# A change to a kernel

A Trainium2 kernel in raw Bass. Each change is traced through the code before it is run; then its result is given, and at the end why.

## The inputs

From the reference program:

~~~python
D_MODEL = 1024
BATCH = 1
SEQ = 256
DEPTH = 2
GRID_W = 64
CTX_LEN = 256
N_MIXERS = 3
MOD_CHUNKS = 6
NORM_EPS = 1e-6
SGU_CHUNK = 128
SGU_WIDTH = 2 * D_MODEL
SGU_GROUPS = 8
SGU_GROUP_DIM = SGU_WIDTH // SGU_GROUPS
POOL_WINDOWS = (2, 4, 8, 16)
POOL_WIDTH = D_MODEL
POOL_GROUPS = len(POOL_WINDOWS)
POOL_GROUP_DIM = POOL_WIDTH // POOL_GROUPS
HEAD_DIM = 128
N_Q_HEADS = D_MODEL // HEAD_DIM
N_KV_HEADS = 2
Q_PER_KV = N_Q_HEADS // N_KV_HEADS
AXIS_DIM = HEAD_DIM // 2
ROPE_THETA = 10000.0
ATTN_BLOCK = 128
PEER_HEADS = 8
PEER_KEYS = 128
PEER_EXPERTS = PEER_KEYS * PEER_KEYS
PEER_TOPK = 16
PEER_QDIM = 256
PEER_HALF = PEER_QDIM // 2
PEER_CHUNK = 128
kernel_name = 'hybrid_diffusion_sgu_pool_gqa_peer'
_drawn_inputs = setup_inputs
def setup_inputs(seed: int = 0) -> dict:
    key = jax.random.key(seed)
    ks = iter(jax.random.split(key, 32))
    def nrm(shape, scale):
        return jax.random.normal(next(ks), shape, jnp.float32) * scale
    d = D_MODEL
    n_sgu = len(range(0, DEPTH, N_MIXERS))
    n_pool = len(range(1, DEPTH, N_MIXERS))
    n_attn = len(range(2, DEPTH, N_MIXERS))
    qkv_w = (N_Q_HEADS + 2 * N_KV_HEADS) * HEAD_DIM
    return {
        'x': nrm((BATCH, SEQ, d), 1.0),
        'c': nrm((BATCH, d), 1.0),
        'ctx': nrm((BATCH, CTX_LEN, d), 1.0),
        'c_ctx': nrm((d,), 1.0),
        'ada_w': nrm((DEPTH, d, MOD_CHUNKS * d), 0.5 * d ** -0.5),
        'ada_b': nrm((DEPTH, MOD_CHUNKS * d), 0.02),
        'norm1_g': 1.0 + nrm((DEPTH, d), 0.05),
        'norm2_g': 1.0 + nrm((DEPTH, d), 0.05),
        'sgu_w_in': nrm((n_sgu, d, 2 * SGU_WIDTH), d ** -0.5),
        'sgu_v_gain': 1.0 + nrm((n_sgu, SGU_WIDTH), 0.05),
        'sgu_w_s': nrm((n_sgu, SGU_GROUPS, SGU_CHUNK, SGU_CHUNK), SGU_CHUNK ** -0.5),
        'sgu_b_s': 1.0 + nrm((n_sgu, SGU_GROUPS, SGU_CHUNK), 0.05),
        'sgu_w_out': nrm((n_sgu, SGU_WIDTH, d), SGU_WIDTH ** -0.5),
        'pool_w_in': nrm((n_pool, d, POOL_WIDTH), d ** -0.5),
        'pool_w_grp': nrm((n_pool, POOL_GROUPS, POOL_GROUP_DIM, POOL_GROUP_DIM), POOL_GROUP_DIM ** -0.5),
        'pool_scale': 1.0 + nrm((n_pool, POOL_WIDTH), 0.05),
        'pool_w_out': nrm((n_pool, POOL_WIDTH, d), POOL_WIDTH ** -0.5),
        'attn_w_qkv': nrm((n_attn, d, qkv_w), d ** -0.5),
        'attn_q_gain': 1.0 + nrm((n_attn, HEAD_DIM), 0.05),
        'attn_k_gain': 1.0 + nrm((n_attn, HEAD_DIM), 0.05),
        'attn_w_o': nrm((n_attn, N_Q_HEADS * HEAD_DIM, d), (N_Q_HEADS * HEAD_DIM) ** -0.5),
        'peer_w_q': nrm((DEPTH, d, PEER_HEADS * PEER_QDIM), d ** -0.5),
        'peer_k1': nrm((DEPTH, PEER_HEADS, PEER_KEYS, PEER_HALF), PEER_HALF ** -0.5),
        'peer_k2': nrm((DEPTH, PEER_HEADS, PEER_KEYS, PEER_HALF), PEER_HALF ** -0.5),
        'peer_u': nrm((DEPTH, PEER_EXPERTS, d), d ** -0.5),
        'peer_v': nrm((DEPTH, PEER_EXPERTS, d), PEER_HEADS ** -0.5),
        'final_gain': 1.0 + nrm((d,), 0.05),
    }
def setup_inputs(seed=0):
    import zlib
    import numpy as np
    out = dict(_drawn_inputs(seed))
    spreads = {}
    factors = {'norm2_g': 2.966, 'sgu_v_gain': 4.01, 'sgu_b_s': 4.168, 'pool_scale': 4.04}
    for name, (base, spread) in spreads.items():
        noise = np.random.default_rng([zlib.crc32(name.encode()), seed]).standard_normal(out[name].shape)
        drawn = base * np.exp(spread * noise) if base else spread * noise
        out[name] = __import__('jax').numpy.asarray(drawn.astype(out[name].dtype))
    for name, factor in factors.items():
        out[name] = (out[name] * factor).astype(out[name].dtype)
    return out
~~~

## The kernel

This version passes the check below. Parts that the changes do not touch are left out, as marked.

~~~python
from contextlib import ExitStack
import concourse.bass as bass
import numpy as np
from concourse import mybir
P = 128
D = 1024
KT = D // P
T = 256
TT = T // P
LAYERS = 2
CHUNKS = 6
EPS = 1e-6
# ... lines 13 to 18 left out
HK = HEADS * TOPK
# ... lines 20 to 22 left out
RAW = 4
BANKS = 4
HALF = 512
# ... lines 26 to 32 left out
BASE = {}
# ... lines 34 to 37 left out
def build(nc, xt_d, c_d, ada_d, adab_d, n1_d, n2_d, fg_d, w_in_d, vg_d, ws_d, bs_d, w_out_d, p_in_d, p_grp_d,
# ... lines 39 to 50 left out
    with ctx:
        def sb(name, shape, dt=fp32, at=None):
            return (at or ctx).enter_context(nc.sbuf_tensor(name, shape, dt))
        def sem(name):
            return ctx.enter_context(nc.semaphore(name))
        XT = sb("XT", [P, KT, T])
        with ExitStack() as one:
            raw = [sb(f"raw{s}", [P, KT * P], at=one) for s in range(RAW)]
        wL = [sb(f"wL{s}", [P, KT * P], f32r) for s in range(RAW)]
        wH = [sb(f"wH{s}", [P, KT * P], f32r) for s in range(RAW)]
# ... lines 61 to 90 left out
        gs = sb("gs", [P, 5, KT])
        eps = sb("eps", [P, 1])
        mean_w = sb("mean_w", [P, P])
# ... lines 94 to 104 left out
        with ExitStack() as mix:
# ... lines 106 to 109 left out
            sq = sb("sq", [P, KT, T], at=mix)
# ... lines 111 to 120 left out
        front_raw = []
        for under, count in ((64, 4), (88, 2), (104, 2)):
            with ExitStack() as fr:
                sb(f"under_front{under}", [P, under * T], at=fr)
                front_raw += [sb(f"front_raw{under}_{x}", [P, D], at=fr) for x in range(count)]
        front_raw.append(ada_f[0])
# ... lines 127 to 136 left out
            S = sb("S", [P, TT, 2 * HEADS, KEYS], at=tk)
# ... lines 138 to 149 left out
            R = sb("R", [P, EXP_TILES, T], at=rr)
        with ExitStack() as oo:
            sb("under_otok", [P, 88 * T], at=oo)
            otok = sb("otok", [P, TT, D], at=oo)
        ring = [ctx.enter_context(nc.psum_tensor(f"ring{b}", [P, 512], fp32)) for b in range(BANKS)]
        O = [ctx.enter_context(nc.psum_tensor(f"O{b}", [P, 512], fp32)) for b in range(2)]
        O23 = ctx.enter_context(nc.psum_tensor("O23", [P, D], fp32))
# ... lines 157 to 163 stand in the diff
        s_silu = sem("s_silu")
        s_ada = [sem(f"s_ada{x}") for x in range(4)]
        s_gates = [sem(f"s_gates{x}") for x in range(6)]
        s_front = [sem(f"s_front{x}") for x in range(16)]
        s_half = sem("s_half")
        s_hl = sem("s_hl")
        s_sum = sem("s_sum")
# ... lines 171 to 177 left out
        s_raw = [sem(f"s_raw{x}") for x in range(RAW)]
# ... lines 179 to 183 left out
        s_pe = sem("s_pe")
# ... lines 185 to 187 left out
        s_sq = sem("s_sq")
        s_sq_half = sem("s_sq_half")
        s_ms = sem("s_ms")
        s_tot = sem("s_tot")
        s_std = sem("s_std")
        s_inv = sem("s_inv")
        s_rstd = sem("s_rstd")
        s_first_l = sem("s_first_l")
        s_unit = sem("s_unit")
# ... lines 197 to 202 stand in the diff
        s_gained = sem("s_gained")
        s_spread = sem("s_spread")
        s_hH = sem("s_hH")
        s_hin = sem("s_hin")
        s_vc = sem("s_vc")
        s_ssq = sem("s_ssq")
        s_vstd = sem("s_vstd")
# ... lines 210 to 236 left out
        def pool_bank(n):
            return (O[0], O[1], O[2], O[3], ring[2], ring[3], O[0], O[1])[n]
        def gate_bank(g, tt):
            return (ring[0], ring[1], ring[2], ring[3], O[0], O[1], O[2], O[3])[2 * g + tt]
        def score_bank(b, tt):
            return O[2 * (b % 2) + tt]
# ... lines 243 to 252 left out
        small_loads = [(n2[:, :], n2_d), (fg[:, :], fg_d), (vg[:, :], vg_d), (ps[:, :], ps_d), (bs[:, :, :], bs_d),
# ... lines 254 to 258 left out
        ADA_FRONT, ADA_U0, ADA_V0, ADA_U1 = 2 * KT, 5 * KT, 6 * KT, 11 * KT
# ... lines 260 to 268 left out
        BLOCK_GROUPS = 3
        FRONT_RAW = range(3, 12)
        def raw_count(t):
            skipped = sum(x % RAW == t % RAW for x in FRONT_RAW)
            return 16 * (t // RAW + 1) - (16 * skipped if t >= FRONT_RAW.stop else 0)
        BLOCK_TILES = 4 * BLOCK_GROUPS
# ... lines 275 to 287 left out
        for n, us in enumerate(STEP_US):
# ... lines 289 to 298 left out
        def _(sp):
            def load(src, base, i, s, first=False):
                if not first:
                    sp.wait_ge(s_pe, 4 * i + (base + s - 3))
                tile = src[s] if first else src[ds(4 * i + s, 1)]
                sp.dma_start(raw[s % RAW][:, :], tile).then_inc(s_raw[s % RAW], 16)
            def load_early(m):
                if m >= ADA_FRONT + 4:
                    sp.wait_ge(s_acc, m - 6 + 1)
                sp.dma_start(ada_m[gate_slot(m)][:, :], ada_d[m]).then_inc(s_gates[gate_slot(m)], 16)
            def load_ada(place, m):
                sp.wait_ge(s_acc, m - len(place) + 1)
                sp.dma_start(place[m % len(place)][:, :], ada_d[m]).then_inc(s_ada[m % 4], 16)
            def load_front(n):
                sp.dma_start(ada_f[n][:, :], ada_d[n // 2 + (KT, 0)[n % 2]]).then_inc(s_front[n], 16)
            def load_gate(t):
                if t in FRONT_RAW:
                    if t == FRONT_RAW[-1]:
# ... lines 317 to 352 stand in the diff
            for t in range(16):
                load(stream_dram["w_u", 0], W_U, t // 4, t % 4)
                if t in U_LOADS:
                    load_early(m)
                    m += 1
            for t in range(16):
                load(stream_dram["w_out", 0], W_OUT, t // 4, t % 4)
                if t in OUT_LOADS:
                    load_early(m)
                    m += 1
            for name, layer, tiles in STREAM[3:]:
                src, base = stream_dram[name, layer], BASE[name, layer]
                done = 0
                if name == "w_q":
                    for s in range(4):
                        load(src, base, 0, s)
                    if layer == 0:
                        sp.wait_ge(s_acc, ADA_U0)
                        sp.dma_start(keys[:, 0], k1_d[0]).then_inc(s_keys, 16)
                        sp.dma_start(keys[:, 1], k2_d[0]).then_inc(s_keys, 16)
                        sp.wait_ge(s_mixed, SGU_FT)
                    else:
                        sp.wait_ge(s_pooled, PG)
                    sp.wait_ge(s_raw[0], raw_count(base))
                    sp.dma_start(spare[:, :], src[4]).then_inc(s_raw[0], 16)
                    for s in range(1, 4):
                        load(src, base, 1, s)
                    done = 8
                if name == "u":
                    with sp.Fori(0, BAND // 4) as i:
                        for s in range(4):
                            load(src, base, i, s)
                    for k in range(KT):
                        for s in range(4):
                            load(src, base, BAND // 4 + k, s)
                        if k == 0:
                            sp.wait_ge(s_sel, layer + 1)
                        load_ada(ada_u, ADA_U[layer] + k)
                    done = BAND + 4 * KT
                if (name, layer) == ("v", 0):
                    with sp.Fori(0, V_LO // 4) as i:
                        for s in range(4):
                            load(src, base, i, s)
                    with sp.Fori(0, (V_HI - V_LO) // 12) as x:
                        for s in range(12):
                            load(src, base, 3 * x + V_LO // 4, s)
# ... lines 399 to 401 left out
                with sp.Fori(done // 4, tiles // 4) as i:
                    for s in range(4):
                        load(src, base, i, s)
            for p, (lo, hi) in enumerate(((0, 2), (2, 4), (4, BY_DVE))):
                sp.wait_ge(s_hf, p + 1)
                sp.dma_start(out_d[:, lo:hi, :], hf[:, lo:hi, :]).then_inc(s_out, 16)
            sp.wait_ge(s_out, 80)
        @block.gpsimd
        def _(pool):
            pool.memset(ident[:, :], 0.0).then_inc(s_const, 1)
            pool.memset(mean_w[:, :], 1.0 / D).then_inc(s_const, 1)
# ... lines 413 to 418 left out
            def low_second(base, i, s, n=1, place=None):
                pool.wait_ge(s_h, 4 * i + (base + s + 1))
                nc.gpsimd.tensor_tensor(wL[s % RAW][:, HALF:], (place or raw[s % RAW])[:, HALF:],
                                        wH[s % RAW][:, HALF:].bitcast(fp32), ALU.subtract).then_inc(s_l1, n)
            def low_early(s, n=1):
                pool.wait_ge(s_h, W_OUT + s + 1)
                for at in range(0, D, 2 * P):
                    ins = nc.gpsimd.tensor_tensor(wL[s][:, at:at + 2 * P], raw[s][:, at:at + 2 * P],
                                                  wH[s][:, at:at + 2 * P].bitcast(fp32), ALU.subtract)
                ins.then_inc(s_l1, n)
# ... lines 429 to 440 stand in the diff
                                        ALU.subtract).then_inc(s_low_p, 1)
# ... lines 442 to 449 stand in the diff
                    low_out(0, 3)
                    with pool.Fori(1, 4) as i:
                        for s in range(4):
                            low_out(i, s)
                else:
                    for s in (2, 3):
# ... lines 456 to 462 left out
                if layer == 0:
# ... lines 464 to 468 left out
                    pool.wait_ge(s_pe, BASE["v", 0] + 116)
                    pool.dma_start(keys[:, 0], k1_d[1]).then_inc(s_late, 16)
                    pool.dma_start(keys[:, 1], k2_d[1]).then_inc(s_late, 16)
            for k in range(BY_DVE, KT):
                pool.wait_ge(s_res, TT * KT * LAYERS - KT + k + 1)
                nc.gpsimd.tensor_scalar(gained[:, k - BY_DVE, :], XT[:, k, :], fg[:, k:k + 1], None, ALU.mult)\
# ... lines 475 to 477 left out
            for k in range(BY_DVE, KT):
                nc.gpsimd.tensor_tensor(hf[:, k, :], gained[:, k - BY_DVE, :], spread_out, ALU.mult).then_inc(s_hf_p, 1)
        @block.scalar
        def _(act):
            def split_high(base, i, s, place=None):
                act.wait_ge(s_raw[s % RAW], 16 * i + raw_count(base + s))
                nc.scalar.activation(wH[s % RAW][:, :], (place or raw[s % RAW])[:, :], ACT.Copy).then_inc(s_h, 1)
            def ahead(base, i, s):
                split_high(base, i, s + 3)
            def square(j):
                return nc.scalar.activation(sq[:, j, :], XT[:, j, :], ACT.Square).then_inc(s_sq, 1)
            def root(n):
                for tt in range(TT):
                    act.wait_ge(s_ms, TT * n + tt + 1)
                    nc.scalar.activation(std[:, tt:tt + 1], O[tt][:, 0:1], ACT.Sqrt, bias=eps[:, :]).then_inc(s_std, 1)
            def high_h(n, k):
                act.wait_ge(s_xn, KT * n + k + 1)
                nc.scalar.activation(hH[:, k, :], sq[:, k, :], ACT.Identity,
                                     bias=modcol(n // 2, 3 * (n % 2), k, 1)).then_inc(s_hH, 1)
            def norm(n):
                root(n)
# ... lines 499 to 503 left out
            def gated_high(f, count):
                act.wait_ge(s_gf, count)
                nc.scalar.activation(gH[:, f, :], UV[:, SGU_FT + f, :], ACT.Copy).then_inc(s_gH, 1)
            def warm():
                nc.scalar.activation(tick[:, 6:7], eps[:, :], ACT.Gelu)
            def warm_root():
                nc.scalar.activation(tick[:, 6:7], eps[:, :], ACT.Sqrt)
            for dst, src in bias_loads:
                act.dma_start(dst, src).then_inc(s_bias, 16)
            act.wait_ge(s_first, 16)
# ... lines 514 to 541 stand in the diff
            act.wait_ge(s_unit, 1)
            for g in range(4):
                front_h(2 * g)
                front_high(3 * g + 1)
                front_h(2 * g + 1)
                front_high(3 * g + 2)
                if g < 3:
                    front_high(3 * g + 3)
            act.wait_ge(s_acc, ADA_FRONT)
            for x in range(2):
                nc.scalar.activation(cond[:, x * HALF:x * HALF + HALF], O[2 + x][:, :], ACT.Copy).then_inc(s_cond, 1)
            warm()
            for layer in range(LAYERS):
                if layer == 0:
                    def tokens_out(g):
                        act.wait_ge(s_pe, (10, 11, 12, 16)[g])
                        for c in range(TT):
                            nc.scalar.activation(vtok[:, c, g * HALF:g * HALF + HALF], gate_bank(g, c)[:, :], ACT.Gelu)\
                                .then_inc(s_bank_a, 2)
                    def tokens_squared(g):
                        for c in range(TT):
                            act.wait_ge(s_bank_a, 4 + 4 * g + 2 * c + 2)
                            nc.scalar.activation((sq, hf)[c][:, 2 * g:2 * g + 2, :].rearrange("p a b -> p (a b)"),
                                                 vtok[:, c, g * HALF:g * HALF + HALF], ACT.Square,
# ... lines 566 to 577 left out
                    for t in range(16):
                        ahead(W_U, t // 4, t % 4)
                        if t == 0:
                            tokens_squared(3)
                            act.wait_ge(s_ssq, 1)
                            nc.scalar.activation(vstd[:, :], ssum[:, :], ACT.Sqrt, bias=eps[:, :], scale=1.0 / SGU_W)\
                                .then_inc(s_vstd, 1)
                        act.wait_ge(s_pe, W_U + t + 1)
# ... lines 586 to 591 left out
                    act.wait_ge(s_small, SMALL)
                    act.wait_ge(s_sv, SGU_FT)
                    for x in range(2):
                        nc.scalar.activation(O[2 + x][:, :], cond[:, x * HALF:x * HALF + HALF], ACT.Copy).then_inc(s_filled, 1)
# ... lines 596 to 606 left out
                else:
# ... lines 608 to 613 left out
                    def tile_out(j):
                        act.wait_ge(s_pe, base + j + 1)
# ... lines 616 to 657 left out
                for t in range(16):
                    if t == 1:
                        act.wait_ge(s_pe, BASE["w_q", layer] + 1)
# ... lines 661 to 663 left out
                    act.wait_ge(s_pe, BASE["w_q", layer] + t + 1)
                    if t < QUERY_NARROW:
                        nc.scalar.activation(UV[:, t, :], ring[t % 4][:, 0:T], ACT.Copy).then_inc(s_bank_a, 1)
                    else:
                        nc.scalar.activation(UV[:, t, :], ring[t % 4][:, T:2 * T], ACT.Copy).then_inc(s_query, 1)
                def experts(lo, hi):
                    with act.Fori(lo // 4, hi // 4) as i:
                        for s in range(4):
                            ahead(BASE["u", layer], i, s)
                            act.wait_ge(s_pe, 4 * i + (BASE["u", layer] + s + 1))
# ... lines 674 to 678 left out
                def search_experts(lo, hi, first=False):
                    with act.Fori(lo // 4, hi // 4) as i:
                        for s in range(4):
# ... lines 682 to 687 left out
                            act.wait_ge(s_pe, 4 * i + (BASE["u", layer] + s + 1))
# ... lines 689 to 694 left out
                for t in range(40, 44):
# ... lines 696 to 699 left out
                    act.wait_ge(s_pe, BASE["u", layer] + t + 1)
                    nc.scalar.activation(R[:, t, :], ring[t % 4][:, T:2 * T], ACT.Copy).then_inc(s_hl, 1)
# ... lines 702 to 710 left out
                def wide_experts(lo, hi):
                    with act.Fori(lo // 4, hi // 4) as i:
                        for s in range(4):
# ... lines 714 to 716 left out
                            act.wait_ge(s_pe, 4 * i + (BASE["u", layer] + BAND + s + 1))
# ... lines 718 to 725 left out
                def split_gated(i, s, first=False):
                    if not first:
                        act.wait_ge(s_pe, 4 * i + (BASE["v", layer] + s - 3))
                    nc.scalar.activation(gateH[s % 4][:, :], R[:, ds(4 * i + s, 1), :].rearrange("p a t -> p (a t)"),
                                         ACT.Copy).then_inc(s_gH2, 1)
                last = BAND // 4 - 1
                for s in range(4):
# ... lines 733 to 739 left out
                    act.wait_ge(s_pe, BASE["u", layer] + BAND + 4 * last + s + 1)
                    nc.scalar.activation(R[:, BAND + 4 * last + s, :], ring[s][:, T:2 * T], ACT.Copy).then_inc(s_hl, 1)
# ... lines 742 to 770 left out
                nc.scalar.activation(otok[:, 0, 0:512], O[0][:, :], ACT.Copy).then_inc(s_oc_a, 1)
# ... lines 772 to 775 left out
                act.wait_ge(s_pe, base + EXP_TILES)
                nc.scalar.activation(otok[:, 1, 0:512], O[2][:, :], ACT.Copy).then_inc(s_oc_a, 1)
# ... lines 778 to 785 left out
            nc.scalar.activation(spread_out, O[3][:, 0:T], ACT.Copy).then_inc(s_spread, 1)
# ... lines 787 to 790 left out
        def _(dve):
# ... lines 792 to 798 left out
            def low_first(base, i, s, n=1, place=None):
                width = D if base < W_OUT and base + 4 * i + s < W_OUT else HALF
                dve.wait_ge(s_h, 4 * i + (base + s + 1))
                nc.vector.tensor_tensor(wL[s % RAW][:, 0:width], (place or raw[s % RAW])[:, 0:width],
                                        wH[s % RAW][:, 0:width].bitcast(fp32), ALU.subtract).then_inc(s_l0, n)
            def front_low(t):
                dve.wait_ge(s_h, t + 1)
                nc.vector.tensor_tensor(wL[t % RAW][:, :], raw[t % RAW][:, :], wH[t % RAW][:, :].bitcast(fp32),
                                        ALU.subtract).then_inc(s_l0, 4)
            def low_tile(base, i, s):
                dve.wait_ge(s_h, 4 * i + (base + s + 1))
                nc.vector.tensor_tensor(wL[s % RAW][:, :], raw[s % RAW][:, :], wH[s % RAW][:, :].bitcast(fp32),
                                        ALU.subtract).then_inc(s_low, 1)
# ... lines 812 to 822 left out
            def ada_front(n):
                dve.wait_ge(s_front[n], 16)
                add_ada_psum(ada_f[n], n // 2 + (KT, 0)[n % 2])
# ... lines 826 to 828 left out
            def ada_early(m, psum=False):
                dve.wait_ge(s_gates[gate_slot(m)], 16 * ((m - ADA_FRONT + 2) // 6 + (gate_slot(m) > 1)))
# ... lines 831 to 843 left out
            def inverse_root(n):
                dve.wait_ge(s_std, TT * (n + 1))
                nc.vector.reciprocal(inv[:, :], std[:, :]).then_inc(s_inv, 1)
            def scaled(n, k):
                nc.vector.scalar_tensor_tensor(sq[:, k, :], XT[:, k, :], gs[:, n, k:k + 1], O[2][:, 0:T], ALU.mult,
                                               ALU.mult).then_inc(s_xn, 1)
            def low_h(n, k):
                dve.wait_ge(s_hH, KT * n + k + 1)
                nc.vector.scalar_tensor_tensor(hL[:, k, :], sq[:, k, :], modcol(n // 2, 3 * (n % 2), k, 1),
                                               hH[:, k, :].bitcast(fp32), ALU.add, ALU.subtract).then_inc(s_hin, 1)
            def norm(n):
# ... lines 855 to 865 left out
                for k in range(KT):
                    low_h(n, k)
# ... lines 868 to 873 left out
            def add_square(n, j):
                total = O[1][:, T:2 * T]
                if j < 2:
                    return
                dve.wait_ge(s_sq, KT * ((n + 1) // 2) + j)
                if j == 2:
                    after(step(nc.vector.tensor_tensor(total, sq[:, 0, :], sq[:, 1, :], ALU.add)))
                elif j < KT - 1:
                    after(step(nc.vector.tensor_tensor(total, total, sq[:, j - 1, :], ALU.add)))
                else:
                    nc.vector.tensor_tensor(sq[:, KT - 2, :], total, sq[:, KT - 2, :], ALU.add).then_inc(s_tot, 1)
            def residual(layer, chunk, j, bank, half=0):
                return nc.vector.scalar_tensor_tensor(XT[:, j, :], bank[:, half * T:half * T + T],
                                                      modcol(layer, chunk, j, 1), XT[:, j, :], ALU.mult, ALU.add)
# ... lines 888 to 891 left out
            def window_ready(g):
# ... lines 893 to 895 left out
                if g == PG - 1:
                    step(nc.vector.tensor_scalar(place[:, 0:P], iota_b[:, :], 0.0, None, ALU.add))
                    after(step(nc.vector.tensor_scalar(place[:, P:T], iota_b[:, :], float(P), None, ALU.add)))
                half = float(1 << g)
                after(steps[0])
                step(nc.vector.memset(window(3 + g), 0.5 / half))
                step(nc.vector.tensor_scalar(hi_t, ends(place), half, float(T), ALU.add, ALU.min))
                after(step(nc.vector.tensor_scalar(lo_t, ends(place), -half, 0.0, ALU.add, ALU.max)))
                after(step(nc.vector.tensor_tensor(hi_t, hi_t, lo_t, ALU.subtract)))
                step(nc.vector.reciprocal(ends(window(3 + g)), hi_t))
            nc.vector.memset(tick[:, 1:2], 0.0).then_inc(s_bank_v, 4)
            nc.vector.memset(tick[:, 2:3], 0.0).then_inc(s_bank_a, 4)
# ... lines 908 to 938 stand in the diff
                front_low(t)
                ada_early(m)
                m += 1
            low_first(W_U, 0, 0)
            low_first(W_U, 0, 1)
            for layer in range(LAYERS):
                if layer == 0:
                    def gate_tile(f):
                        dve.wait_ge(s_mixed, f + 1)
                        g = f // (SGU_FT // SGU_G)
                        nc.vector.scalar_tensor_tensor(
                            hf[:, f % 8, :].rearrange("p (c t) -> p c t", c=TT),
                            O[f % 4][:, 0:T].rearrange("p (c t) -> p c t", c=TT), vg[:, f:f + 1],
                            bs[:, g:g + 1, :].to_broadcast([P, TT, P]), ALU.mult, ALU.add).then_inc(s_sv, 1)
                    def gate_by(f):
                        dve.wait_ge(s_sv, f + 1)
                        dve.wait_ge(s_bank_a, 4 + SGU_FT + f + 1)
                        nc.vector.tensor_tensor(UV[:, SGU_FT + f, :], hf[:, f % 8, :], UV[:, f, :], ALU.mult)\
                            .then_inc(s_gf, 1)
                    def gated_low(f):
                        dve.wait_ge(s_gH, f + 1)
                        nc.vector.tensor_tensor(gL[:, f, :], UV[:, SGU_FT + f, :], gH[:, f, :].bitcast(fp32),
                                                ALU.subtract).then_inc(s_gL, 1)
                    for t in range(16):
# ... lines 963 to 967 left out
                        if t == 0:
                            dve.wait_ge(s_vc, 8)
                            nc.vector.tensor_reduce(ssum[:, :], ssq[:, :].rearrange("p (c f) -> p c f", c=TT), AX.X,
                                                    ALU.add).then_inc(s_ssq, 1)
                        if t == 1:
                            dve.wait_ge(s_small, SMALL)
                            dve.wait_ge(s_vstd, 1)
                            after(step(nc.vector.reciprocal(ssum[:, :], vstd[:, :])))
                            for c in range(TT):
                                nc.vector.tensor_scalar(wsn[:, c, :], ws[:, :, :].rearrange("p g t -> p (g t)"),
                                                        ssum[:, c:c + 1], None, ALU.mult).then_inc(s_vn, 1)
# ... lines 979 to 995 left out
                    for j in range(KT):
# ... lines 997 to 1004 left out
                        dve.wait_ge(s_pe, W_OUT + 4 * (j // 2) + 3 + j % 2)
# ... lines 1006 to 1008 left out
                else:
# ... lines 1010 to 1015 left out
                    def pooled_low(n):
                        dve.wait_ge(s_gH, SGU_FT + n + 1)
                        f = POOL_ORDER[n]
                        nc.vector.scalar_tensor_tensor(gL[:, n, :], pool_bank(n)[:, 0:T], ps[:, f:f + 1],
                                                       gH[:, n, :].bitcast(fp32), ALU.mult, ALU.subtract).then_inc(s_gL, 1)
                    def pool(j):
# ... lines 1022 to 1036 left out
                        nc.vector.tensor_tensor(pooled, pooled, z2[:, :, PAD:PAD + T], ALU.subtract).then_inc(s_pooled, 1)
                    def low_both(t):
# ... lines 1039 to 1042 left out
                        nc.vector.tensor_tensor(wL[s][:, HALF:], raw[s][:, HALF:], wH[s][:, HALF:].bitcast(fp32),
                                                ALU.subtract).then_inc(s_l1, 1)
# ... lines 1045 to 1061 left out
                    for j in range(KT):
# ... lines 1063 to 1068 left out
                        dve.wait_ge(s_pe, BASE["p_out", 1] + j + 1)
# ... lines 1070 to 1090 left out
                def query_sum(t):
                    dve.wait_ge(s_query, QUERY_WIDE * layer + t - QUERY_NARROW + 1)
                    nc.vector.tensor_tensor(UV[:, t, :], ring[t % 4][:, 0:T], UV[:, t, :], ALU.add).then_inc(s_query_sum, 1)
# ... lines 1094 to 1104 left out
                def topk_step(n):
# ... lines 1106 to 1127 left out
                    elif n == 41:
                        b = best[:, :, :, :].rearrange("p t h k -> p (t h) k")
                        nc.vector.tensor_tensor(ex[:, :, :, :].rearrange("p t h k -> p (t h) k"), b,
                                                b[:, :, 0:1].to_broadcast([P, TT * HEADS, TOPK]),
                                                ALU.subtract).then_inc(s_diff, 1)
# ... lines 1133 to 1140 left out
                    elif n < 68:
                        group, part = (n - 44) // 3, (n - 44) % 3
                        tt, side, hh = group // 4, group // 2 % 2, group % 2
                        half = HK // 2
# ... lines 1145 to 1178 left out
                def times_gates(i, x, odd, band):
                    dve.wait_ge(s_eq, 2 * i + ((2 * layer + band) * NGRP + x + 1))
                    gates = selG[:, ds(2 * GRP * i + GRP * x, GRP), :, :]
                    nc.vector.tensor_tensor(
                        oneA[2 * odd + x][:, :, :, :].rearrange("p t g (n two) -> p t g n two", two=2),
                        oneE[:, :, None, :].to_broadcast([P, GRP, 2, BAND]).rearrange("p t g (n two) -> p t g n two", two=2),
                        gates[:, :, :, None, :].to_broadcast([P, GRP, 2, BAND // 2, 2]), ALU.mult).then_inc(s_one, 1)
                def multiply(i, x, odd, band):
                    dve.wait_ge(s_grid, 2 * i + ((2 * layer + band) * NGRP + x + 1))
                    r = R[:, band * BAND:(band + 1) * BAND, ds(2 * GRP * i + GRP * x, GRP)]
                    nc.vector.tensor_tensor(r, (O, ring)[band][2 * odd + x][:, :].rearrange("p (t n) -> p n t", t=GRP), r,
                                            ALU.mult).then_inc(s_gated, 1)
# ... lines 1191 to 1215 left out
                def search_sum(t):
                    dve.wait_ge(s_hl, wide_before(layer, t + 1))
                    nc.vector.tensor_tensor(R[:, t, :], ring[t % 4][:, 0:T], R[:, t, :], ALU.add).then_inc(s_sum, 1)
# ... lines 1219 to 1238 left out
                def low_gated(i, s):
                    dve.wait_ge(s_gH2, 4 * i + (layer * EXP_TILES + s + 1))
                    gated = ds(4 * i + s, 1)
                    nc.vector.tensor_tensor(gateL[s % 4][:, :],
                                            R[:, gated, :].rearrange("p a t -> p (a t)"),
                                            gateH[s % 4][:, :].bitcast(fp32), ALU.subtract).then_inc(s_gL2, 1)
                def whole_sum(i, s):
                    dve.wait_ge(s_hl, 4 * i + wide_before(layer, BAND + s + 1))
                    row = R[:, ds(4 * i + (BAND + s), 1), :].rearrange("p a t -> p (a t)")
                    nc.vector.tensor_tensor(row, ring[s % 4][:, 0:T], row, ALU.add).then_inc(s_sum, 1)
# ... lines 1249 to 1321 left out
                nc.vector.tensor_copy(otok[:, 0, 512:1024], O[1][:, :]).then_inc(s_oc_v, 1)
                for tt in range(TT):
                    if tt == 1:
                        dve.wait_ge(s_pe, base + EXP_TILES)
                        nc.vector.tensor_copy(otok[:, 1, 512:1024], O[3][:, :]).then_inc(s_oc_v, 1)
# ... lines 1327 to 1337 left out
        def _(pe):
            mm = nc.tensor.matmul
            def tile_product(base, i, s, bank, xH, xL, k0=0, first=True, last=True, pairs=None, whole=None, by_pool=None):
# ... lines 1341 to 1344 left out
                for k in range(KT):
# ... lines 1346 to 1351 left out
                    a, b = wH[s % RAW][:, k * P:k * P + P], wL[s % RAW][:, k * P:k * P + P]
                    mm(bank[:, 0:T], a, xH[:, k0 + k, :], start=(first and k == 0), stop=False)
                    mm(bank[:, 0:T], a, xL[:, k0 + k, :], start=False, stop=False)
                    ins = mm(bank[:, 0:T], b, xH[:, k0 + k, :], start=False, stop=(last and k == KT - 1))
                ins.then_inc(s_pe, 1)
            def first_tiles(base, n, emptied, before, count):
                def high(t, k):
                    mm(ring[t][:, 0:T], wH[t][:, k * P:k * P + P], hH[:, k, :], start=(k == 0), stop=False)
                    mm(ring[t][:, 0:T], wL[t][:, k * P:k * P + P], hH[:, k, :], start=False, stop=False)
                def low(t, k):
                    ins = mm(ring[t][:, 0:T], wH[t][:, k * P:k * P + P], hL[:, k, :], start=False, stop=(k == KT - 1))
                    if k == KT - 1:
                        ins.then_inc(s_pe, 1)
                def weights(half, tiles):
                    pe.wait_ge((s_l0, s_l1)[half], base - HALVES[base >= BASE["p_in", 1]] + tiles)
# ... lines 1367 to 1383 left out
                    weights(1, 3)
                    for k in range(4, KT):
                        high(2, k)
                        low(2, k)
            def gate_block(g, s, kk):
                k = 2 * s + kk
                if g == 0:
# ... lines 1391 to 1397 stand in the diff
                low = wL[n % RAW][:, kk * HALF:kk * HALF + HALF]
                for tt in range(TT):
                    a = hH[:, k, tt * P:tt * P + P]
                    mm(gate_bank(g, tt)[:, :], a, high, start=(k == 0), stop=False)
                    mm(gate_bank(g, tt)[:, :], a, low, start=False, stop=False)
                if g == 0:
                    pe.wait_ge(s_hin, k + 1)
                for tt in range(TT):
                    ins = mm(gate_bank(g, tt)[:, :], hL[:, k, tt * P:tt * P + P], high, start=False, stop=(k == KT - 1))
                if kk:
                    ins.then_inc(s_pe, 1)
# ... lines 1409 to 1415 left out
            def mean(n, j):
                first = KT - 2 if n % 2 else 0
                if n % 2 and j == first:
                    pe.wait_ge(s_tot, n // 2 + 1)
                else:
                    pe.wait_ge(s_sq, KT * ((n + 1) // 2) + j + 1)
                for tt in range(TT):
                    ins = mm(O[tt][:, 0:P], sq[:, j, tt * P:tt * P + P], mean_w[:, :], start=(j == first), stop=(j == KT - 1))
                    if j == KT - 1:
                        ins.then_inc(s_ms, 1)
            def spread(n, bank=None):
                pe.wait_ge(s_inv, n + 1)
                for tt in range(TT):
                    ins = mm((O[2] if bank is None else bank)[:, tt * P:tt * P + P], inv[:, tt:tt + 1].to_broadcast([P, P]), ident[:, :],
                             start=True, stop=True)
                ins.then_inc(s_rstd, 1)
            def keep_clock(n, bank=None):
                for _ in range(n):
                    mm((ring[3] if bank is None else bank)[:, 0:P], mean_w[:, :], ident[:, :], start=True, stop=True)
            def mix_tile(f):
# ... lines 1436 to 1439 left out
                for c in range(TT):
                    ins = mm(O[f % 4][:, c * P:c * P + P], vtok[:, c, f * P:f * P + P],
                             wsn[:, c, f // (SGU_FT // SGU_G) * P:f // (SGU_FT // SGU_G) * P + P], start=True, stop=True)
                ins.then_inc(s_mixed, 1)
            def group_product(n):
# ... lines 1445 to 1451 left out
                for kk in range(2):
                    at, k = (2 * f + kk) * P, f // 2 * 2 + kk
                    ins = mm(pool_bank(n)[:, 0:T], wg[:, at:at + P], vtok[:, 0, k * T:k * T + T],
                             start=(kk == 0), stop=(kk == 1))
                ins.then_inc(s_pg, 1)
            def scores(layer, j):
# ... lines 1458 to 1466 left out
                for tt in range(TT):
                    ins = mm(score_bank(b, tt)[:, j % 4 * P:j % 4 * P + P], UV[:, j, tt * P:tt * P + P],
                             keys[:, j % 2, j // 2, :], start=True, stop=True)
                    if j % 4 == 3:
                        ins.then_inc(s_sc, 1)
            pe.wait_ge(s_const, 5)
            pe.wait_ge(s_silu, 1)
            for k in range(KT):
                ins = mm(O[2 + k // 4][:, k % 4 * P:k % 4 * P + P], csT[:, k:k + 1].to_broadcast([P, P]), ident[:, :],
# ... lines 1476 to 1484 stand in the diff
            for layer in range(LAYERS):
                if layer == 0:
                    for s in range(4):
                        gate_block(0, s, 0)
                        if s == 0:
                            gate_block(1, s, 0)
                        gate_block(0, s, 1)
                        if s:
# ... lines 1493 to 1499 stand in the diff
                    pe.wait_ge(s_cond, 2)
                    for s in range(4):
                        gate_block(3, s, 0)
                        gate_block(3, s, 1)
                    for t in range(16):
                        pe.wait_ge(s_bank_a, (6, 8, 10, 12)[t] if t < 4 else 16 + t + 1)
# ... lines 1506 to 1508 left out
                    for t in range(2 * KT):
                        i, s = t // 4, t % 4
                        j, kk = 2 * i + s % 2, s // 2
                        if t < 2:
                            pe.wait_ge(s_bank_a, 4 + 16 + 13 + t)
                        if kk == 0:
                            pe.wait_ge(s_bank_v, j + 1)
                        tile_product(W_OUT, i, s, ring[j % 4], gH, gL, KT * kk, first=(kk == 0), last=(kk == 1),
                                     pairs=(s_gL, KT * kk, 2) if t in (0, 2) else None)
                        if t == 13:
                            pe.wait_ge(s_sv, SGU_FT)
                else:
# ... lines 1521 to 1523 left out
                    def out_blocks(j, lo, hi):
                        for k in range(lo, hi):
# ... lines 1526 to 1529 left out
                            a, b = wH[j % RAW][:, k * P:k * P + P], wL[j % RAW][:, k * P:k * P + P]
                            mm(ring[j % 4][:, 0:T], a, gH[:, k, :], start=(k == 0), stop=False)
                            mm(ring[j % 4][:, 0:T], a, gL[:, k, :], start=False, stop=False)
                            ins = mm(ring[j % 4][:, 0:T], b, gH[:, k, :], start=False, stop=(k == KT - 1))
                        if hi == KT:
                            ins.then_inc(s_pe, 1)
# ... lines 1536 to 1574 left out
                def query_product(i, s):
# ... lines 1576 to 1584 left out
                    ins.then_inc(s_pe, 1)
# ... lines 1586 to 1604 left out
                def wide_product(base, i, s, bank, lows, made):
# ... lines 1606 to 1617 left out
                    ins.then_inc(s_pe, 1)
# ... lines 1619 to 1662 left out
                def values(i, s, first=False):
# ... lines 1664 to 1667 left out
                    ins.then_inc(s_pe, 1)
# ... lines 1669 to 1677 left out
                def token_mean(tt, j):
                    pe.wait_ge(s_sq_half, KT * (TT * layer + tt) + j + 1)
                    ins = mm(O[tt][:, 0:P], sq[:, j, tt * P:tt * P + P], mean_w[:, :], start=(j == 0), stop=(j == KT - 1))
                    if j == KT - 1:
                        ins.then_inc(s_ms, 1)
# ... lines 1683 to 1708 left out
                token_values(2, 1, 1).then_inc(s_pe, 1)
                turned(0, 1)
                token_values(3, 1, 0, last=True)
                token_values(3, 1, 1, last=True).then_inc(s_pe, 1)
# ... lines 1713 to 1773 left out
~~~

## The check

Each version is built for the chip and then run in the instruction-level simulator with its race detector on. The run must end, and the outputs must be finite and agree with the reference within bounds. A version can fail by a data race, a semaphore race, a deadlock, NaN or inf, wrong values, a read of memory that it has not written, or a refusal by the build. The simulator fills memory that was never written with NaN and refuses most reads of bytes that still belong to an earlier tile.

## Change 1, to the kernel above

~~~diff
--- before.py
+++ after.py
@@ -157,7 +157,7 @@
         O += [O23[:, 0:HALF], O23[:, HALF:]]
         s_first = sem("s_first")
         s_bias = sem("s_bias")
-        s_x = sem("s_x")
+        s_x = [sem(f"s_x{x}") for x in range(2)]
         s_keys = sem("s_keys")
         s_small = sem("s_small")
         s_const = sem("s_const")
@@ -197,6 +197,7 @@
         s_fraw = [sem(f"s_fraw{x}") for x in range(9)]
         s_gain = sem("s_gain")
         s_rooted = sem("s_rooted")
+        s_pairs_sq = sem("s_pairs_sq")
         s_xn = sem("s_xn")
         s_hf = sem("s_hf")
         s_hf_p = sem("s_hf_p")
@@ -317,36 +318,33 @@
                         sp.wait_ge(s_acc, 1)
                     sp.dma_start(front_raw[t - 3][:, :], stream_dram["w_v", 0][t]).then_inc(s_fraw[t - 3], 16)
                 else:
-                    if t >= RAW:
-                        sp.wait_ge(s_pe, t - RAW + 1)
+                    if BLOCK_TILES <= t < BLOCK_TILES + 3:
+                        sp.wait_ge(s_first_l, (3, 4, 6)[t - BLOCK_TILES])
                     sp.dma_start(raw[t % RAW][:, :], stream_dram["w_v", 0][t]).then_inc(s_raw[t % RAW], 16)
             def load_ada_v(x, k):
                 sp.wait_ge(s_acc, KT * x + (ADA_V0 + k - 3))
                 sp.dma_start(ada_v[k % 4][:, :], ada_d[ds(KT * x + (ADA_V0 + k), 1)]).then_inc(s_ada[k % 4], 16)
             sp.dma_start(csT[:, :], c_d).then_inc(s_first, 16)
-            sp.dma_start(XT[:, :, :], xt_d).then_inc(s_x, 16)
+            for x in range(2):
+                sp.dma_start(XT[:, 4 * x:4 * x + 4, :], xt_d[:, 4 * x:4 * x + 4, :]).then_inc(s_x[x], 16)
             for g in range(4):
+                load_front(4 * g)
                 if g == 0:
                     load_gate(0)
-                load_front(4 * g)
                 load_front(4 * g + 1)
-                load_gate(3 * g + (g == 0))
+                if g:
+                    load_gate(3 * g)
+                load_gate(3 * g + 1)
                 load_front(4 * g + 2)
                 load_front(4 * g + 3)
-                if g:
-                    load_gate(3 * g + 1)
                 load_gate(3 * g + 2)
+            m = ADA_FRONT
+            for t in range(BLOCK_TILES, 16):
+                load_gate(t)
+                load_early(m)
+                m += 1
             for dst, src in small_loads:
                 sp.dma_start(dst, src).then_inc(s_small, 16)
-            m = ADA_FRONT
-            for t in range(BLOCK_TILES, 16):
-                if t == BLOCK_TILES:
-                    load_early(m)
-                    m += 1
-                if t < BLOCK_TILES + 3:
-                    load_early(m)
-                    m += 1
-                load_gate(t)
             for t in range(2):
                 load_early(m)
                 m += 1
@@ -429,12 +427,12 @@
             def low_out(i, s, n=1):
                 pool.wait_ge(s_h, 4 * i + (W_OUT + s + 1))
                 nc.gpsimd.tensor_tensor(wL[s][:, :], raw[s][:, :], wH[s][:, :].bitcast(fp32), ALU.subtract).then_inc(s_l1, n)
-            def front_low(t):
+            def front_low(t, half):
                 pool.wait_ge(s_h, t + 1)
-                for at in (0, HALF):
-                    src = front_raw[t - 3] if t in FRONT_RAW else raw[t % RAW]
-                    nc.gpsimd.tensor_tensor(wL[t % RAW][:, at:at + HALF], src[:, at:at + HALF],
-                                            wH[t % RAW][:, at:at + HALF].bitcast(fp32), ALU.subtract).then_inc(s_first_l, 1)
+                at = half * HALF
+                src = front_raw[t - 3] if t in FRONT_RAW else raw[t % RAW]
+                nc.gpsimd.tensor_tensor(wL[t % RAW][:, at:at + HALF], src[:, at:at + HALF],
+                                        wH[t % RAW][:, at:at + HALF].bitcast(fp32), ALU.subtract).then_inc(s_first_l, 1)
             def low_whole(base, i, s):
                 pool.wait_ge(s_h, 4 * i + (base + s + 1))
                 nc.gpsimd.tensor_tensor(wL[s % RAW][:, :], raw[s % RAW][:, :], wH[s % RAW][:, :].bitcast(fp32),
@@ -442,8 +440,12 @@
             for layer in range(LAYERS):
                 base, end = (0, BASE["p_in", 1])[layer], BASE["u", layer]
                 if layer == 0:
-                    for t in range(BLOCK_TILES):
-                        front_low(t)
+                    for s in range(4):
+                        for half in range(2):
+                            front_low(3 * s, half)
+                            front_low(3 * s + 1, half)
+                        for half in range(2):
+                            front_low(3 * s + 2, half)
                     low_early(0, W_OUT + 1)
                     low_early(1)
                     low_early(2)
@@ -514,28 +516,30 @@
             nc.scalar.activation(csT[:, :], csT[:, :], ACT.Silu).then_inc(s_silu, 1)
             act.wait_ge(s_const, 5)
             warm_root()
-            act.wait_ge(s_x, 16)
             for j in range(KT):
+                if j % 4 == 0:
+                    act.wait_ge(s_x[j // 4], 16)
                 square(j)
+            root(0)
             split_high(W_V, 0, 0)
-            root(0)
             def front_h(k):
                 act.wait_ge(s_acc, 2 * k + 1)
                 nc.scalar.activation(gs[:, 0, k:k + 1], modcol(0, 1, k, 1), ACT.Identity, scale=n1[:, k:k + 1],
                                      bias=adab[:, KT + k:KT + k + 1]).then_inc(s_gain, 1)
-                act.wait_ge(s_rooted, k + 1)
-                act.wait_ge(s_gain, 2 * k + 1)
-                nc.scalar.activation(sq[:, k, :], sq[:, k, :], ACT.Copy, scale=gs[:, 0, k:k + 1]).then_inc(s_xn, 1)
+                if k:
+                    act.wait_ge(s_rooted, k)
+                    act.wait_ge(s_gain, 2 * k + 1)
+                    nc.scalar.activation(sq[:, k, :], sq[:, k, :], ACT.Copy, scale=gs[:, 0, k:k + 1]).then_inc(s_xn, 1)
                 act.wait_ge(s_acc, 2 * k + 2)
                 nc.scalar.activation(modcol(0, 0, k, 1), modcol(0, 0, k, 1), ACT.Identity,
                                      bias=adab[:, k:k + 1]).then_inc(s_gain, 1)
                 act.wait_ge(s_gain, 2 * k + 2)
                 high_h(0, k)
             def front_high(t):
+                if t >= RAW:
+                    act.wait_ge(s_pe, t - RAW + 1)
                 if t in FRONT_RAW:
                     act.wait_ge(s_fraw[t - 3], 16)
-                    if t >= RAW:
-                        act.wait_ge(s_pe, t - RAW + 1)
                     nc.scalar.activation(wH[t % RAW][:, :], front_raw[t - 3][:, :], ACT.Copy).then_inc(s_h, 1)
                 else:
                     split_high(W_V, 0, t)
@@ -908,31 +912,42 @@
             dve.wait_ge(s_bias, BIAS)
             nc.vector.scalar_tensor_tensor(adab[:, KT:2 * KT], adab[:, KT:2 * KT], 1.0, n1[:, 0:KT], ALU.add, ALU.mult)\
                 .then_inc(s_unit, 1)
+            for n, (a, b) in enumerate(((0, 1), (2, 3), (4, 5), (1, 3))):
+                dve.wait_ge(s_sq, b + 1)
+                if n == 3:
+                    dve.wait_ge(s_pairs_sq, 2)
+                nc.vector.tensor_tensor(sq[:, b, :], sq[:, a, :], sq[:, b, :], ALU.add).then_inc(s_pairs_sq, 1)
             dve.wait_ge(s_row, 2)
             def rooted(k):
                 nc.vector.tensor_tensor(sq[:, k, :], XT[:, k, :], O[1][:, 0:T], ALU.mult).then_inc(s_rooted, 1)
             ada_front(0)
+            inverse_root(0)
             ada_front(1)
-            inverse_root(0)
-            dve.wait_ge(s_x, 16)
+            for x in range(2):
+                dve.wait_ge(s_x[x], 16)
             dve.wait_ge(s_rstd, 1)
-            rooted(0)
+            dve.wait_ge(s_gain, 1)
+            nc.vector.scalar_tensor_tensor(sq[:, 0, :], XT[:, 0, :], gs[:, 0, 0:1], O[1][:, 0:T], ALU.mult,
+                                           ALU.mult).then_inc(s_xn, 1)
             rooted(1)
+            low_h(0, 0)
             ada_front(2)
-            low_h(0, 0)
             ada_front(3)
-            for k in (2, 3, 4):
+            for k in (2, 3):
                 rooted(k)
             low_h(0, 1)
+            for k in (4, 5, 6, 7):
+                rooted(k)
             ada_front(4)
-            for k in (5, 6, 7):
-                rooted(k)
             ada_front(5)
-            for k in range(3, KT):
-                low_h(0, k - 1)
+            ada_front(6)
+            low_h(0, 2)
+            ada_front(7)
+            low_h(0, 3)
+            for k in range(4, KT):
                 ada_front(2 * k)
                 ada_front(2 * k + 1)
-            low_h(0, KT - 1)
+                low_h(0, k)
             dve.wait_ge(s_cond, 2)
             m = ADA_FRONT
             for t in range(BLOCK_TILES, 16):
@@ -1391,7 +1406,7 @@
                     pe.wait_ge(s_hH, k + 1)
                 n = BLOCK_GROUPS * s + g if g < BLOCK_GROUPS else BLOCK_TILES + s
                 if g < BLOCK_GROUPS:
-                    pe.wait_ge(s_first_l, 2 * n + kk + 1)
+                    pe.wait_ge(s_first_l, 6 * s + (4 + kk if g == 2 else 2 * kk + g) + 1)
                 elif kk == 0:
                     pe.wait_ge(s_l0, 4 * s + 4)
                 high = wH[n % RAW][:, kk * HALF:kk * HALF + HALF]
@@ -1476,9 +1491,14 @@
                          start=True, stop=True)
                 if k % 4 == 3:
                     ins.then_inc(s_row, 1)
-            keep_clock(6)
-            for j in range(KT):
-                mean(0, j)
+            for j in (3, 5, 6, 7):
+                pe.wait_ge(s_sq, j + 1)
+                if j < 6:
+                    pe.wait_ge(s_pairs_sq, {5: 3, 3: 4}[j])
+                for tt in range(TT):
+                    ins = mm(O[tt][:, 0:P], sq[:, j, tt * P:tt * P + P], mean_w[:, :], start=(j == 3), stop=(j == KT - 1))
+                    if j == KT - 1:
+                        ins.then_inc(s_ms, 1)
             keep_clock(6)
             spread(0, O[1])
             keep_clock(8, ring[2])
@@ -1493,7 +1513,7 @@
                             gate_block(1, s, 0)
                         gate_block(1, s, 1)
                         if s == 0:
-                            pe.wait_ge(s_rooted, KT)
+                            pe.wait_ge(s_rooted, KT - 1)
                         gate_block(2, s, 0)
                         gate_block(2, s, 1)
                     pe.wait_ge(s_acc, ADA_FRONT)
~~~

### Trace

1. Hunks in order.
 - `s_x` becomes two semaphores, and `s_pairs_sq` is new.
 - `load_gate`: the wait `s_pe >= t - RAW + 1` goes. Tiles 12 to 14 wait on `s_first_l` at 3, 4, 6, and tile 15 waits on nothing.
 - The XT load is split in two, the front loads are reordered, and tiles 12 to 15 are issued right after the front, interleaved with `load_early`, ahead of the small loads.
 - GpSimd's `front_low` takes one half at a time, in a new order per group of three tiles.
 - ACT: per-half waits for XT, `root(0)` before `split_high`, `front_h(0)` without its own scaling, and the `s_pe` wait in `front_high` moved up.
 - DVE: four pair sums of `sq`, a fused product for k = 0, and a new order of `rooted`, `ada_front`, `low_h`.
 - PE: the `s_first_l` threshold, a mean over j = 3, 5, 6, 7, the first `keep_clock(6)` dropped, and `s_rooted` at `KT - 1`.

2. XT split. Each half covers 4 k-rows and adds 16 to its own semaphore. ACT waits `s_x[0]` before j = 0 and `s_x[1]` before j = 4, so `square(j)` reads landed bytes. DVE waits for both before its first printed read of XT. No other printed line names `s_x`. Closed.

3. Pair sums. The pairs are (0,1), (2,3), (4,5), (1,3). `dve.wait_ge(s_sq, b + 1)` gives 2, 4, 6, 4, so both squares exist. The fourth also waits `s_pairs_sq >= 2`, so `sq[1]` and `sq[3]` hold their sums; afterwards `sq[3]` = 0+1+2+3 and `sq[5]` = 4+5. PE takes j = 3 at `s_pairs_sq >= 4`, j = 5 at 3, and j = 6, 7 at `s_sq` 7, 8. The start flag is on j == 3 and stop on 7, and `s_ms` gets two increments, as `root(0)` wants. Every square is counted once.

4. Scaled rows. Could ACT and DVE disagree about k = 0? DVE waits `s_rstd >= 1` and `s_gain >= 1`, reads `gs[:, 0, 0:1]` and raises `s_xn` to 1; `high_h(0, 0)` waits for 1. `rooted` runs for 1, 2, 3, 4, 5, 6, 7, so `s_rooted` is k after row k, matching `act.wait_ge(s_rooted, k)` and PE's 7. The fused op has one PSUM tensor input, `O[1]`, and two SBUF operands, which is legal. Its write of `sq[0]` comes after `s_rstd`, hence after the mean matmuls have read their rows.

5. Possible cycle. Before `low_h(0, 0)` DVE has done `ada_front(0)` and `(1)`, enough for `front_h(0)`. Before `low_h(0, 1)` it has done `ada_front(2)`, `(3)` and `rooted(1)`, enough for `front_h(1)`. `low_h(0, 2)` follows `ada_front(4)`, `(5)`; `low_h(0, 3)` follows `(6)`, `(7)`; later ones follow their own pair. ACT's `front_high(4)` waits `s_pe >= 1`, reached by tile 0, which needs only rows 0 and 1. No cycle appears.

6. GpSimd order. In group s = 0 the counts are: tile 0 half 0 → 1, tile 1 half 0 → 2, tile 0 half 1 → 3, tile 1 half 1 → 4, tile 2 → 5, 6. The PE formula gives g=0: 1, 3; g=1: 2, 4; g=2: 5, 6. For s = 3 these become 19, 21; 20, 22; 23, 24. They agree.

7. New load waits. Tile 12 goes to `raw[0]`, 13 to `raw[1]`, 14 to `raw[2]`, 15 to `raw[3]`. The values 3, 4, 6 are exactly when the lows of tiles 0, 1, 2 have been taken, and `front_low` itself waits on `s_h`, so ACT's read is over too. As sources, `raw[0..2]` are finished with. `raw[3]` has no earlier w_v source, since tiles 3 to 11 go to `front_raw`. The question is whether these bytes have another name.

8. Allocation: `with ExitStack() as one:` holds only `raw = [sb(..., at=one) ...]`. The block closes there, and the next statement is `wL = [sb(f"wL{s}", [P, KT * P], f32r) ...]`. Closing the context frees the four tensors, so the allocations of `wL` start where `raw` started. Both are four tensors of 1024 × 4 = 4096 bytes per partition, so `wL[s]` lies on `raw[s]`. The `under_front` and `under_otok` stacks use the same freeing to place overlays. The subtraction `wL[s] = raw[s] - wH[s]` is therefore in place.

9. With that alias, the removed `s_pe` wait guarded PE's reads of the low part. `load` has the same form: `sp.wait_ge(s_pe, 4 * i + (base + s - 3))`. For tile 12 the old threshold was 9, meaning tiles 0 to 8 consumed, and `wL[0]` carries tiles 0, 4 and 8.

10. After the change, tile 12 issues at `s_first_l >= 3`. At that count GpSimd has only written the low part of tile 0 into `wL[0]`. PE may still be reading it through `low = wL[n % RAW][...]`, and GpSimd later writes tile 4 (`front_raw[1]` source) and tile 8 to the same bytes. Nothing printed orders the DMA after those. SP's other preceding waits are not enough: `load_gate(11)` waits only `s_acc >= 1`, and `load_early(16)` to `(19)` do not wait because m < `ADA_FRONT + 4`.

11. Tile 15 has no wait of its own and writes `raw[3]` = `wL[3]`, where GpSimd puts the lows of tiles 3, 7 and 11 and PE reads them. SP has only seen `s_first_l >= 6` by tile 14, before even tile 3's lows at 7. The DMA write and these accesses are unordered in both directions. The Trainium skill's DMA page says the completion semaphore is the ordering available, and no consumer of tiles 3 to 11 waits on `s_raw[3]` at that point.

12. Weighing. The arithmetic of the means, row scaling and thresholds holds, and no deadlock shows. The load of tiles 12 to 15 on top of live `wL` slots is unordered on every schedule, starting with tile 12 against PE's reads of tile 0 and GpSimd's writes of tile 4. Wrong low parts would follow, but the race detector should meet the overlapping access first. The forecast is a data race in SBUF between the weight DMA and the accesses to `wL`.

Verdict before the run: it fails with a data race (chance of passing: 6 in 100).

### Result

The version failed with a data race.

~~~text
RaceCondition: Single-core race (core 0)
WRITE(raw0) without proper synchronization with prior op READ(wL0) which is PE instruction #36, but this WRITE is only synchronized with PE instructions through #24. The current op is SDMA packets on HWDGE queue of SP (qSPDynamicHW) engines 0,1,2,3,4,5,6,7,8,9,10,11,12,13,14,15 (#31 on engine 0).
Prior Instruction I-8264 :  PE Matmult out=[dt.float32@ring1_set:[[512, 128], [1, 512]]] in=[dt.float32r@wL0_set:[[1024, 128], [1, 512]], dt.float32r@hX_set+128:[[4096, 128], [1, 128]]] start_tensor_calc=False stop_tensor_calc=False tile_size=(128, 128) tile_position=(0, 0) 
Current Instruction I-85 :  SP DMACopy wait:S[s_first_l]>=3 out=[dt.float32@raw0_set:[[1024, 128], [1, 1024]]] in=[dt.float32@in_w_in_set+3670016:[[1024, 128], [1, 1024]]] queue=qSPDynamicHW mode=Copy oob_is_err=True cce_op=AluOpType.bypass single_packet=False ant_dge_precooked=True  update:S[s_raw0]+=16
~~~

## Trying a fix

Steps 9 to 11 found this. I-85 is tile 12's load into `raw0` at `s_first_l>=3`. Its bytes are `wL0`, read by I-8264 (PE #36), but the write is ordered only through #24. Tiles 12 to 15 all need PE's own count back.

~~~diff
--- before.py
+++ after.py
@@ -319,6 +319,6 @@
                     sp.dma_start(front_raw[t - 3][:, :], stream_dram["w_v", 0][t]).then_inc(s_fraw[t - 3], 16)
                 else:
-                    if BLOCK_TILES <= t < BLOCK_TILES + 3:
-                        sp.wait_ge(s_first_l, (3, 4, 6)[t - BLOCK_TILES])
+                    if t >= RAW:
+                        sp.wait_ge(s_pe, t - RAW + 1)
                     sp.dma_start(raw[t % RAW][:, :], stream_dram["w_v", 0][t]).then_inc(s_raw[t % RAW], 16)
             def load_ada_v(x, k):
~~~

Counts 9, 10, 11 and 12 cover the last PE reads of each slot, tiles 8 to 11, and through them GpSimd's and ACT's earlier accesses. No cycle appears: every front load precedes these waits, and tiles 0 to 11 need no early or small load. The split means, the fused row and the new load order remain. The main risk is a second fault in left-out lines that the early stop hid. Chance of passing: 88 in 100.

The patched version passed the check.

The run confirms that the restored wait removes the race and that no second fault shows in the simulator; the patched version was not run on a chip. The patch cures the fault for tiles 12 to 15. It gives up their earlier issue, and `load_early(16)` to `(19)` now queue behind `s_pe` 9 to 12. That tiles 0 to 11 need no early or small load rested partly on left-out lines.

## Why change 1 failed

The rule, from the code: a load into `raw[s]` must follow the last use of `wL[s]`, not just the last use of the raw data. `s_first_l` counts lows that GpSimd has made, not lows that PE has read. The removed `sp.wait_ge(s_pe, t - RAW + 1)` gave that order before the change.

A run on a chip could give wrong values. The Trainium skill's overview page says engines meet only at semaphores, so the DMA may replace low parts still to be read, and the lows of tiles 4 and 8 may later overwrite tile 12's raw weights. Not run.

The trace in hindsight. The forecast was right, with the right cause. Step 8 decided it, by finding that `wL` takes the bytes of the closed `raw` stack; step 10 then named the reported pair. Two slips. Step 11 says "before even tile 3's lows at 7". Only the first half is at 7; tile 4's first half is 8 and tile 3's second half is 9, and the conclusion stands. Step 10 lists `load_early(16)` to `(19)` among the waits preceding tile 12's load, but the loop calls `load_gate(t)` before `load_early(m)`, so none of them precedes it; this too leaves the conclusion as it is. The message settles the overlap that step 8 inferred from the allocation. Tile 15's unordered load is a likely second race, not named by the message; the patched version waits there for `s_pe` >= 12, so it does not have it.

To carry over. When a buffer-reuse wait is changed from the last consumer to an earlier producer count, check whether another tensor lies on the same bytes, as one allocated after a closed stack may, and order the reuse after that tensor's earlier reads and writes too.
